# Overlapping the forgetting-attention value projection with the first head's scores: event schedule, probability-tile placement and the marks around them

A Trainium2 kernel in raw Bass, reviewed for correctness before it was run.

## The reference

~~~python
import jax, jax.numpy as jnp
from jax import lax
import numpy as np
D_MODEL = 1024
BATCH = 1
SEQ = 1024
DEPTH = 1
CHUNK = 64
PLE_DIM = 256
HEAD_DIM = 64
SWA_HEADS = 8
SWA_KV_HEADS = 2
SWA_GROUP = SWA_HEADS // SWA_KV_HEADS
WINDOW = 128
SWA_BLOCK = WINDOW
FOX_HEADS = 8
FOX_BLOCK = 128
D_FF = 4 * D_MODEL
N_BRANCH = 2
RMS_EPS = 1e-6
SWA_Q = SWA_HEADS * HEAD_DIM
SWA_KV = SWA_KV_HEADS * HEAD_DIM
FOX_W = FOX_HEADS * HEAD_DIM
GATE_W = N_BRANCH * D_MODEL
SPLIT_POINTS = tuple(np.cumsum([SWA_Q, SWA_KV, SWA_KV, FOX_W, FOX_W, FOX_W, FOX_HEADS]).tolist())
D_IN = SPLIT_POINTS[-1] + GATE_W
def alibi_slopes(n_heads):
    return jnp.asarray(np.array([2.0 ** (-8.0 * (h + 1) / n_heads) for h in range(n_heads)], dtype=np.float32))
def rms_norm(x, g):
    x32 = x.astype(jnp.float32)
    y = x32 * lax.rsqrt(jnp.mean(jnp.square(x32), axis=-1, keepdims=True) + RMS_EPS)
    return (y * g.astype(jnp.float32)).astype(x.dtype)
def sliding_window_attention(q, k, v, sinks):
    B, S = q.shape[0], q.shape[1]
    nb = S // SWA_BLOCK
    SB = SWA_BLOCK
    qb = q.reshape(B, nb, SB, SWA_KV_HEADS, SWA_GROUP, HEAD_DIM)
    kb = k.reshape(B, nb, SB, SWA_KV_HEADS, HEAD_DIM)
    vb = v.reshape(B, nb, SB, SWA_KV_HEADS, HEAD_DIM)
    def band(t):
        prev = jnp.pad(t[:, :-1], ((0, 0), (1, 0), (0, 0), (0, 0), (0, 0)))
        return jnp.concatenate([prev, t], axis=2)
    k_band, v_band = band(kb), band(vb)
    s = jnp.einsum('bnqkgd,bnskd->bnkgqs', qb, k_band).astype(jnp.float32) * (HEAD_DIM ** -0.5)
    qi = jnp.arange(SB)[:, None] + SB
    si = jnp.arange(2 * SB)[None, :]
    chunk_diff = qi // CHUNK - si // CHUNK
    band_ok = (chunk_diff >= 0) & (chunk_diff <= WINDOW // CHUNK)
    real_key = (jnp.arange(nb)[:, None, None] > 0) | (si >= SB)[None]
    mask = band_ok[None] & real_key
    slopes = alibi_slopes(SWA_HEADS).reshape(SWA_KV_HEADS, SWA_GROUP)
    alibi = -slopes[:, :, None, None] * jnp.abs(qi - si).astype(jnp.float32)
    s = jnp.where(mask[None, :, None, None], s + alibi[None, None], -jnp.inf)
    sink = jnp.broadcast_to(sinks.astype(jnp.float32).reshape(SWA_KV_HEADS, SWA_GROUP)[None, None, :, :, None, None],
                            s.shape[:-1] + (1,))
    probs = jax.nn.softmax(jnp.concatenate([s, sink], axis=-1), axis=-1)[..., :-1]
    out = jnp.einsum('bnkgqs,bnskd->bnqkgd', probs.astype(v.dtype), v_band)
    return out.reshape(B, S, SWA_Q)
def forgetting_attention(q, k, v, f_logit):
    B, S = q.shape[0], q.shape[1]
    nb = S // FOX_BLOCK
    log_f = jax.nn.log_sigmoid(f_logit.astype(jnp.float32))
    c = jnp.cumsum(log_f, axis=1)
    c_k = c.transpose(0, 2, 1)
    kh = k.transpose(0, 2, 1, 3)
    vh = v.transpose(0, 2, 1, 3)
    q_blocks = q.reshape(B, nb, FOX_BLOCK, FOX_HEADS, HEAD_DIM).transpose(1, 0, 3, 2, 4)
    c_blocks = c.reshape(B, nb, FOX_BLOCK, FOX_HEADS).transpose(1, 0, 3, 2)
    k_pos = jnp.arange(S)
    scale = HEAD_DIM ** -0.5
    def one_block(args):
        qb, cq, n = args
        s = jnp.einsum('bhqd,bhsd->bhqs', qb, kh).astype(jnp.float32) * scale
        s = s + cq[..., None] - c_k[:, :, None, :]
        q_pos = n * FOX_BLOCK + jnp.arange(FOX_BLOCK)
        s = jnp.where((k_pos[None, :] <= q_pos[:, None])[None, None], s, -jnp.inf)
        probs = jax.nn.softmax(s, axis=-1)
        return jnp.einsum('bhqs,bhsd->bhqd', probs.astype(vh.dtype), vh)
    out = lax.map(one_block, (q_blocks, c_blocks, jnp.arange(nb, dtype=jnp.int32)))
    return out.transpose(1, 0, 3, 2, 4).reshape(B, S, FOX_W)
def first_inputs(seed: int = 0) -> dict:
    key = jax.random.key(seed)
    ks = jax.random.split(key, 18)
    def dense(k, fan_in, fan_out):
        return jax.random.normal(k, (DEPTH, fan_in, fan_out), jnp.float32) * fan_in ** -0.5
    def gain(k, shape):
        return 1.0 + 0.02 * jax.random.normal(k, shape, jnp.float32)
    return {
        "x": jax.random.normal(ks[0], (BATCH, SEQ, D_MODEL), jnp.float32),
        "p": jax.random.normal(ks[1], (DEPTH, BATCH, SEQ, PLE_DIM), jnp.float32),
        "g_mix": gain(ks[2], (DEPTH, D_MODEL)),
        "w_in": dense(ks[3], D_MODEL, D_IN),
        "b_forget": 3.0 + 0.5 * jax.random.normal(ks[4], (DEPTH, FOX_HEADS), jnp.float32),
        "swa_sinks": 0.5 * jax.random.normal(ks[5], (DEPTH, SWA_HEADS), jnp.float32),
        "w_br_swa": dense(ks[6], SWA_Q, D_MODEL),
        "w_br_fox": dense(ks[7], FOX_W, D_MODEL),
        "w_mix_out": dense(ks[8], D_MODEL, D_MODEL),
        "g_mlp": gain(ks[9], (DEPTH, D_MODEL)),
        "w_ff1": dense(ks[10], D_MODEL, D_FF),
        "w_ff2": dense(ks[11], D_FF, D_MODEL),
        "g_ple": gain(ks[12], (DEPTH, D_MODEL)),
        "w_ple_gate": dense(ks[13], D_MODEL, D_MODEL),
        "w_ple_proj": dense(ks[14], PLE_DIM, D_MODEL),
        "g_final": gain(ks[15], (D_MODEL,)),
    }
def first_block(x, p, g_mix, w_in, b_forget, swa_sinks, w_br_swa, w_br_fox, w_mix_out,
              g_mlp, w_ff1, w_ff2, g_ple, w_ple_gate, w_ple_proj, g_final):
    B, S = x.shape[0], x.shape[1]
    h = x
    for i in range(DEPTH):
        u = rms_norm(h, g_mix[i])
        z = u @ w_in[i]
        q_a, k_a, v_a, q_b, k_b, v_b, f_b, gate_logits = jnp.split(z, SPLIT_POINTS, axis=-1)
        y_a = sliding_window_attention(
            q_a.reshape(B, S, SWA_HEADS, HEAD_DIM),
            k_a.reshape(B, S, SWA_KV_HEADS, HEAD_DIM),
            v_a.reshape(B, S, SWA_KV_HEADS, HEAD_DIM),
            swa_sinks[i]) @ w_br_swa[i]
        y_b = forgetting_attention(
            q_b.reshape(B, S, FOX_HEADS, HEAD_DIM),
            k_b.reshape(B, S, FOX_HEADS, HEAD_DIM),
            v_b.reshape(B, S, FOX_HEADS, HEAD_DIM),
            f_b + b_forget[i]) @ w_br_fox[i]
        gates = jax.nn.sigmoid(gate_logits).reshape(B, S, N_BRANCH, D_MODEL)
        mixed = gates[:, :, 0] * y_a + gates[:, :, 1] * y_b
        h = h + mixed @ w_mix_out[i]
        u = rms_norm(h, g_mlp[i])
        h = h + jnp.square(jax.nn.relu(u @ w_ff1[i])) @ w_ff2[i]
        ple_gate = jax.nn.sigmoid(rms_norm(h, g_ple[i]) @ w_ple_gate[i])
        h = h + ple_gate * (p[i] @ w_ple_proj[i])
    return rms_norm(h, g_final)
N_MIXERS = 2
N_POOL_LAYERS = (DEPTH + N_MIXERS - 1) // N_MIXERS
N_GLA_LAYERS = DEPTH // N_MIXERS
POOL_WIDTH = D_MODEL
POOL_WINDOWS = (2, 4, 8, 16)
POOL_GROUPS = len(POOL_WINDOWS)
POOL_GROUP_DIM = POOL_WIDTH // POOL_GROUPS
GLA_HEADS = 4
GLA_KEY_WIDTH = D_MODEL // 2
GLA_VALUE_WIDTH = D_MODEL
GLA_HEAD_K = GLA_KEY_WIDTH // GLA_HEADS
GLA_HEAD_V = GLA_VALUE_WIDTH // GLA_HEADS
GLA_GATE_RANK = 16
GLA_GATE_NORMALIZER = 16.0
GLA_IN_WIDTH = 2 * GLA_KEY_WIDTH + 2 * GLA_VALUE_WIDTH + GLA_GATE_RANK
def rms_norm_2(x, w):
    xf = x.astype(jnp.float32)
    y = xf * lax.rsqrt(jnp.mean(xf * xf, axis=-1, keepdims=True) + RMS_EPS)
    return (y * w.astype(jnp.float32)).astype(x.dtype)
def trailing_mean(u, window):
    seq = u.shape[1]
    cs = jnp.cumsum(u.astype(jnp.float32), axis=1)
    lagged = jnp.pad(cs, ((0, 0), (window, 0), (0, 0)))[:, :seq]
    count = jnp.minimum(jnp.arange(1, seq + 1), window).astype(jnp.float32)
    return ((cs - lagged) / count[None, :, None]).astype(u.dtype)
def pool_mixer(h, in_w, group_w, group_b, scale, out_w):
    b, s, _ = h.shape
    u, gate = jnp.split(h @ in_w, 2, axis=-1)
    ug = u.reshape(b, s, POOL_GROUPS, POOL_GROUP_DIM)
    pooled = jnp.stack([trailing_mean(ug[:, :, g], w) for g, w in enumerate(POOL_WINDOWS)],
                       axis=2) - ug
    mixed = jnp.einsum('bsgc,gcd->bsgd', pooled, group_w) + group_b
    y = mixed.reshape(b, s, POOL_WIDTH) * scale * jax.nn.silu(gate)
    return y @ out_w
def gla_mixer(h, in_w, gk_w, gk_b, head_norm_w, out_w):
    b, s, _ = h.shape
    n_chunks = s // CHUNK
    f32 = jnp.float32
    proj = h @ in_w
    q, k, v, gate, gk_low = jnp.split(
        proj, [GLA_KEY_WIDTH, 2 * GLA_KEY_WIDTH, 2 * GLA_KEY_WIDTH + GLA_VALUE_WIDTH,
               2 * GLA_KEY_WIDTH + 2 * GLA_VALUE_WIDTH], axis=-1)
    log_g = jax.nn.log_sigmoid((gk_low @ gk_w + gk_b).astype(f32)) / GLA_GATE_NORMALIZER
    def to_chunks(t, d):
        return t.astype(f32).reshape(b, n_chunks, CHUNK, GLA_HEADS, d)
    qc = to_chunks(q, GLA_HEAD_K) * (GLA_HEAD_K ** -0.5)
    kc = to_chunks(k, GLA_HEAD_K)
    vc = to_chunks(v, GLA_HEAD_V)
    cum = jnp.cumsum(to_chunks(log_g, GLA_HEAD_K), axis=2)
    cum_last = cum[:, :, -1:]
    e_pos, e_neg = jnp.exp(cum), jnp.exp(-cum)
    fwd = jnp.einsum('bnthk,bnshk->bnhts', qc * e_pos, kc * e_neg)
    bwd = jnp.einsum('bnthk,bnshk->bnhts', qc * e_neg, kc * e_pos)
    idx = jnp.arange(CHUNK)
    lower = idx[:, None] >= idx[None, :]
    scores = jnp.where(lower, fwd, bwd)
    o_intra = jnp.einsum('bnhts,bnshv->bnthv', scores, vc)
    q_dec = qc * e_pos
    k_dec = kc * jnp.exp(cum_last - cum)
    chunk_decay = jnp.exp(cum_last[:, :, 0])
    def step(state, inp):
        q_n, k_n, v_n, d_n = inp
        o_n = jnp.einsum('bthk,bhkv->bthv', q_n, state)
        state = state * d_n[..., None] + jnp.einsum('bthk,bthv->bhkv', k_n, v_n)
        return state, o_n
    xs = (jnp.moveaxis(q_dec, 1, 0), jnp.moveaxis(k_dec, 1, 0),
          jnp.moveaxis(vc, 1, 0), jnp.moveaxis(chunk_decay, 1, 0))
    state0 = jnp.zeros((b, GLA_HEADS, GLA_HEAD_K, GLA_HEAD_V), f32)
    _, o_inter = lax.scan(step, state0, xs)
    o = (o_intra + jnp.moveaxis(o_inter, 0, 1)).reshape(b, s, GLA_HEADS, GLA_HEAD_V)
    o = o * lax.rsqrt(jnp.mean(o * o, axis=-1, keepdims=True) + RMS_EPS) * head_norm_w.astype(f32)
    y = o.reshape(b, s, GLA_VALUE_WIDTH).astype(h.dtype) * jax.nn.silu(gate)
    return y @ out_w
def second_inputs(seed: int = 0) -> dict:
    key = jax.random.key(seed)
    ks = jax.random.split(key, 16)
    nrm = jax.random.normal
    f32 = jnp.float32
    NP, NG = N_POOL_LAYERS, N_GLA_LAYERS
    return {
        "x": nrm(ks[0], (BATCH, SEQ, D_MODEL), f32),
        "norm_w": 1.0 + 0.02 * nrm(ks[1], (DEPTH, D_MODEL), f32),
        "pool_in_w": nrm(ks[2], (NP, D_MODEL, 2 * POOL_WIDTH), f32) * D_MODEL ** -0.5,
        "pool_group_w": nrm(ks[3], (NP, POOL_GROUPS, POOL_GROUP_DIM, POOL_GROUP_DIM), f32) * POOL_GROUP_DIM ** -0.5,
        "pool_group_b": 0.02 * nrm(ks[4], (NP, POOL_GROUPS, POOL_GROUP_DIM), f32),
        "pool_scale": 1.0 + 0.1 * nrm(ks[5], (NP, POOL_WIDTH), f32),
        "pool_out_w": nrm(ks[6], (NP, POOL_WIDTH, D_MODEL), f32) * POOL_WIDTH ** -0.5,
        "gla_in_w": nrm(ks[7], (NG, D_MODEL, GLA_IN_WIDTH), f32) * D_MODEL ** -0.5,
        "gla_gk_w": nrm(ks[8], (NG, GLA_GATE_RANK, GLA_KEY_WIDTH), f32) * GLA_GATE_RANK ** -0.5,
        "gla_gk_b": 0.02 * nrm(ks[9], (NG, GLA_KEY_WIDTH), f32),
        "gla_head_norm_w": 1.0 + 0.02 * nrm(ks[10], (NG, GLA_HEAD_V), f32),
        "gla_out_w": nrm(ks[11], (NG, GLA_VALUE_WIDTH, D_MODEL), f32) * GLA_VALUE_WIDTH ** -0.5,
        "final_norm_w": 1.0 + 0.02 * nrm(ks[12], (D_MODEL,), f32),
    }
def second_block(x, norm_w, pool_in_w, pool_group_w, pool_group_b, pool_scale, pool_out_w,
              gla_in_w, gla_gk_w, gla_gk_b, gla_head_norm_w, gla_out_w, final_norm_w):
    h = x
    for i in range(DEPTH):
        normed = rms_norm_2(h, norm_w[i])
        j = i // N_MIXERS
        if i % N_MIXERS == 0:
            h = h + pool_mixer(normed, pool_in_w[j], pool_group_w[j], pool_group_b[j],
                               pool_scale[j], pool_out_w[j])
        else:
            h = h + gla_mixer(normed, gla_in_w[j], gla_gk_w[j], gla_gk_b[j],
                              gla_head_norm_w[j], gla_out_w[j])
    return rms_norm_2(h, final_norm_w)
def setup_inputs(seed=0):
    out = dict(first_inputs(seed))
    for name, value in second_inputs(seed + 1).items():
        if name != "x":
            out[name + "_2"] = value
    return out
def reference(
    x, p, g_mix, w_in, b_forget, swa_sinks, w_br_swa, w_br_fox, w_mix_out, g_mlp, w_ff1, w_ff2,
    g_ple, w_ple_gate, w_ple_proj, g_final, norm_w_2, pool_in_w_2, pool_group_w_2,
    pool_group_b_2, pool_scale_2, pool_out_w_2, gla_in_w_2, gla_gk_w_2, gla_gk_b_2,
    gla_head_norm_w_2, gla_out_w_2, final_norm_w_2,
):
    x = first_block(
        x, p, g_mix, w_in, b_forget, swa_sinks, w_br_swa, w_br_fox, w_mix_out, g_mlp, w_ff1,
        w_ff2, g_ple, w_ple_gate, w_ple_proj, g_final,
    )
    return second_block(
        x, norm_w_2, pool_in_w_2, pool_group_w_2, pool_group_b_2, pool_scale_2, pool_out_w_2,
        gla_in_w_2, gla_gk_w_2, gla_gk_b_2, gla_head_norm_w_2, gla_out_w_2, final_norm_w_2,
    )
_drawn_inputs = setup_inputs
def setup_inputs(seed=0):
    import zlib
    import numpy as np
    out = dict(_drawn_inputs(seed))
    spreads = {}
    factors = {'g_mix': 7.282,
     'swa_sinks': 8.0,
     'g_mlp': 3.03,
     'g_ple': 8.0,
     'norm_w_2': 4.33,
     'pool_group_b_2': 5.348,
     'final_norm_w_2': 2.831}
    for name, (base, spread) in spreads.items():
        noise = np.random.default_rng([zlib.crc32(name.encode()), seed]).standard_normal(out[name].shape)
        drawn = base * np.exp(spread * noise) if base else spread * noise
        out[name] = __import__('jax').numpy.asarray(drawn.astype(out[name].dtype))
    for name, factor in factors.items():
        out[name] = (out[name] * factor).astype(out[name].dtype)
    return out
~~~

## The kernel before

This version passed the check below.

Parts that the change does not touch are left out, as marked.

~~~python
from contextlib import ExitStack
import numpy as np
import concourse.bass as bass
from concourse import mybir
F32 = mybir.dt.float32
F32R = mybir.dt.float32r
ALU = mybir.AluOpType
ACT = mybir.ActivationFunctionType
AX_X = mybir.AxisListType.X
P = 128
D = 1024
NT = 8
EPS = 1e-6
FAR = 1e38
class Queue:
    def __init__(self, sem):
        self.sem, self.count, self.ops, self.met = sem, 0, [], {}
    def wait(self, *marks):
        for m in marks:
            if m is None:
                continue
            if isinstance(m, list):
# ... lines 23 to 34 left out
    def run(self, eng):
        for fn, sem, n in self.ops:
            if fn is None:
                eng.wait_ge(sem, n)
            elif sem is None:
                fn(eng)
            else:
                fn(eng).then_inc(sem, n)
class DmaSem:
    def __init__(self, sem):
        self.sem, self.count = sem, 0
def build(nc, A, out):
    ctx = ExitStack()
    with ctx:
        def new_sem(name):
            return ctx.enter_context(nc.semaphore(name))
        SIZE = 212832
        arena = ctx.enter_context(nc.sbuf_tensor("arena", [P, SIZE // 4], F32))
# ... lines 53 to 57 left out
        K = 1024
        NRING = 6
        RH = at("RH", 0, [P, NRING, 1024], F32R)
        RAW = at("RAW", 24 * K, [P, NRING, 1024])
        RL = at("RL", 24 * K, [P, NRING, 1024], F32R)
        o = 48 * K
        CST = at("CST", o, [P, 4, 128])
        o += 2048
        INV = at("INV", o, [P, 4, 16])
        o += 256
        SM = at("SM", o, [P, 256])
        o += 1024
        OGB = o
        GB = at("GB", o, [P, D])
        o += 4096
        OH = o
        H = at("H", OH, [P, NT, D])
        OU = OH + 32 * K
        UH = at("UH", OU, [P, NT, D], F32R)
        UL = at("UL", OU + 32 * K, [P, NT, D], F32R)
        OX = OU + 64 * K
        ident, causal, tri, ones = (CST[:, i, :] for i in range(4))
        PS = ctx.enter_context(nc.psum_tensor("PS", [P, 8, 512], F32))
# ... lines 81 to 110 left out
        gates_d = nc.dram_tensor("gates_scratch", [16, P, D], F32, kind="Internal").ap()
        h2_d = nc.dram_tensor("h2_scratch", [P, NT, D], F32, kind="Internal").ap()
# ... lines 113 to 189 left out
        turn, held = [0], []
        def banks(n):
            got = []
            while len(got) < n:
# ... lines 194 to 196 left out
            return got
        def products(groups, ks, order="kout", release=(), between=None):
            if order == "seq" and not release:
                split_all_but(0)
# ... lines 201 to 232 left out
            return ends
        def bank(b, n=512):
            return PS[:, b, 0:n]
        u_ready = [None] * NT
        def by_columns(slab, j, half, b, hi=None, lo=None, ready=None, cols=(0, 512)):
# ... lines 238 to 243 left out
            return (PS[:, b, cols[0]:cols[1]], b, operands)
        def by_tokens(slab, t, b, c0=0, c1=512, hi=None, lo=None, ready=None, o_ap=None):
            hi, lo = hi or UH, lo or UL
            def operands(k):
# ... lines 248 to 253 left out
        XS = [at(f"XT{i}", OX + 4096 * i, [P, D]) for i in range(NT)]
# ... lines 255 to 320 left out
        VB = at("VB", OH, [P, 8, NT, P], F32R)
        KD = at("KD", OX, [P, 2, 2, D], F32R)
        VA = at("VA", OX + 16 * K, [P, NT, 2, P], F32R)
        QS = at("QS", OH, [P, 4, D], F32R)
        STG = [at(f"STG{i}", OX + 40 * K + 4096 * i, [P, 2, 512], F32R) for i in range(4)]
        GST = [at(f"GST{i}", OX + 32 * K + 2048 * i, [P, 512]) for i in range(2)]
        BIAS = at("BIAS", OX + 48 * K, [P, 8, 256])
        FT = at("FT", OX + 24 * K, [P, 6, 64])
        CT = at("CT", OX + 26 * K, [P, P])
        cn_d = nc.dram_tensor("cn_scratch", [64, P], F32, kind="Internal").ap()
        qa_d, qb_d, kb_d = (nc.dram_tensor(f"{n}_scratch", [4, 2, P, D], F32, kind="Internal").ap()
# ... lines 332 to 334 left out
        def spill(dst, scale, done):
# ... lines 336 to 345 left out
            return evac
        def first_half_first(slab, between, evac):
            for hf in range(2):
                bs = banks(4)
# ... lines 350 to 382 left out
        F = small(64)
# ... lines 384 to 422 left out
        C = small(64)
# ... lines 424 to 472 left out
        T = [at(f"T{i}", OH + (16 + 4 * i) * K, [P, D]) for i in range(2)]
        PRH, PRL = (at(f"PR{n}", OH + (24 + 4 * i) * K, [P, 2, 512], F32R) for i, n in enumerate("HL"))
        OA = [at("OA0", OX + 24 * K, [P, 2, D]), at("OA1", OX + 40 * K, [P, 2, D])]
        TMP = [at(f"TMP{i}", OGB + 2048 * i, [P, 512]) for i in range(2)]
# ... lines 477 to 507 left out
        events = []
        def plan(when, fn, *args):
            events.append((when, len(events), fn, args))
        mx, nm, es, den = (F[:, 16 * i:16 * i + 16] for i in range(4))
        scored, windows = {}, []
        class Window:
            def __init__(self, i, g, n):
# ... lines 515 to 521 left out
                self.t_before, self.pr_before = [windows[i - n] if i >= n else None for n in (2, 1)]
                windows.append(self)
            def scores(self, r):
                g, n, b = self.g, self.n, 4 + r
                s0 = P * self.tiles[0]
                pe.wait(freed[b], kd_done, qs_ready[g])
                for x in range(2):
                    for part in range(2):
                        self.end = pe.do(lambda e, a=2 * r + x, x=x, part=part: e.matmul(
                            PS[:, b, 256 * x:256 * x + 256], QS[:, a, P * n:P * n + P],
                            KD[:, g, part, s0:s0 + 256], start=(part == 0), stop=(part == 1)),
                                         signal=(x == 1 and part == 1))
            def bias(self, r):
                i, g, w, tv, b = self.i, self.g, self.w, self.tv, 4 + r
                t_free = self.t_before.turned[self.t_before.last] if self.t_before else None
                for x in range(2):
                    a = 2 * r + x
                    c = 4 * (i % 4) + a
                    self.top = freed[b] = scored[i] = dve.do(lambda e, a=a, x=x, c=c: e.tensor_tensor_reduce(
                        tv[:, a, :], PS[:, b, 256 * x:256 * x + w], BIAS[:, 4 * g + a, 256 - w:256],
                        1.0, -FAR, ALU.add, ALU.max, mx[:, c:c + 1]), self.end, bias_ready, t_free, x_read,
                                                             c_done)
            def maximum(self):
                sk, q = snk[:, 4 * self.g:4 * self.g + 4], self.q
                m = dve.do(lambda e: e.tensor_tensor(mx[:, q], mx[:, q], sk, ALU.max), self.top, sc_ready)
                self.shift = pool.do(lambda e: e.tensor_scalar(nm[:, q], mx[:, q], -1.0, None, ALU.mult), m)
                self.sink = pool.do(lambda e: e.tensor_tensor(es[:, q], sk, mx[:, q], ALU.subtract), m)
            def probs(self, r):
                tv, q = self.tv, self.q
                if r == 0:
                    self.summed.append(act.do(lambda e: e.activation(es[:, q], es[:, q], ACT.Exp), self.sink))
                for a in (2 * r, 2 * r + 1):
                    c = 4 * (self.i % 4) + a
                    m = act.do(lambda e, a=a, c=c: e.activation(tv[:, a, :], tv[:, a, :], ACT.Exp, bias=nm[:, c:c + 1],
                                                                accum_out=den[:, c:c + 1]), self.shift)
                self.summed.append(m)
            def inverse(self):
                q = self.q
                d = dve.do(lambda e: e.tensor_tensor(den[:, q], den[:, q], es[:, q], ALU.add), self.summed)
                self.rden = dve.do(lambda e: e.reciprocal(den[:, q], den[:, q]), d)
            def norm(self):
                tv, q, w = self.tv, self.q, self.w
                self.normed = pool.do(lambda e: e.tensor_tensor(tv, tv, den[:, q].unsqueeze(2).to_broadcast([P, 4, w]),
                                                                ALU.mult), self.rden, self.summed)
            def turn(self, k):
                self.turned[k] = transposes(6, [self.tv[:, a, P * k:P * k + P] for a in range(4)], self.normed)
            def split_high(self, k):
# ... lines 569 to 573 left out
            def values(self, k):
# ... lines 575 to 578 left out
                for part, pr in enumerate((PRH, PRL)):
                    m = pe.do(lambda e, pr=pr, part=part: e.matmul(
                        bank(b), VA[:, tile, g, :], pr[:, k, :], start=(k == 0 and part == 0),
                        stop=(k == last and part == 1)), signal=(part == 1))
                self.valued[k] = m
                if k == last:
                    dst = OA[g][:, :, P * self.n:P * self.n + P]
                    view = lambda r: (lambda v: v.rearrange("p (j r c) -> p j r c", j=2, r=2)[:, :, r, :])
                    self.sum = Sum(b, (view(0), dst), (view(1), dst), m)
            def schedule(self, at):
                for r in range(2):
                    plan(at, self.scores, r)
                    plan(at + 1, self.bias, r)
                    plan(at + 2 + r, self.probs, r)
                plan(at + 1, self.maximum)
                plan(at + 4, self.inverse)
                plan(at + 4, self.norm)
                for k in range(self.last + 1):
                    plan(at + 8.5 + 2.75 * k, self.turn, k)
                    plan(at + 8.5 + 2.75 * k, self.split_high, k)
                    plan(at + 8.5 + 2.75 * k, self.split_low, k)
                    plan(at + 10.5 + 2.5 * k, self.values, k)
                plan(at + 14.5, lambda: self.sum.act())
                plan(at + 14.5, lambda: self.sum.dve(oa_free[self.g]))
                if self.i == NT - 1:
                    plan(at + 2, lambda: load_qs(1, scored[self.i]))
        gst_ds = [dsem(f"gst{i}") for i in range(2)]
        gate_stored = {}
        stored = [None] * 2
        for g in range(2):
            for n in range(NT):
                Window(NT * g + n, g, n).schedule(10 + 6.75 * (NT * g + n) + 1.5 * g)
        events.sort(key=lambda v: v[:2])
        steps = [0]
        def due(until):
            while events and events[0][0] <= until:
                _, _, fn, args = events.pop(0)
                fn(*args)
        def step():
            due(steps[0])
            steps[0] += 1
        for s in range(4):
            for j in range(4):
                bs = [2 * (j % 2), 2 * (j % 2) + 1]
                ends = products([by_columns(S_gt[s], j, h, bs[h]) for h in range(2)], range(8), "kout",
                                release=[S_gt[s]] if j == 3 else (), between={k: step for k in range(8)})
                for h in range(2):
                    g = GST[h][:, :]
                    freed[bs[h]] = m = act.do(lambda e, g=g, b=bs[h]: e.activation(g, bank(b), ACT.Copy), ends[h], stored[h])
                    gate_stored[4 * s + j, h] = stored[h] = dma(gates_d[4 * s + j, :, 512 * h:512 * h + 512], g,
                                                                gst_ds[h], m)
        due(1000)
        window_end = [(pe.sem, pe.count), (dve.sem, dve.count)]
        QK = [(at(f"Q{n}", oq, [P, D], F32R), at(f"K{n}", ok, [P, 2, D], F32R)) for n, oq, ok in (
            ("E", OX + 32 * K, OU + 56 * K), ("O", OU, OU + 4 * K), ("F", OX + 4 * K, OX + 8 * K))]
        NC = [at(f"NC{n}", on, [P, D]) for n, on in (("E", OU + 36 * K), ("O", OX + 48 * K), ("F", OX + 52 * K))]
        BAND, EYE = at("BAND", OX + 36 * K, [P, 3 * P], F32R), at("EYE", OX + 38 * K, [P, P], F32R)
        for dst, src in ((EYE[:, :], ident), (BAND[:, P:2 * P], causal)):
            act.do(lambda e, dst=dst, src=src: e.activation(dst, src, ACT.Copy), c_ready)
        for k, v in ((0, 0.0), (2, -FAR)):
            band_done = act.do(lambda e, k=k, v=v: e.activation(BAND[:, P * k:P * k + P], causal, ACT.Copy,
                                                                 bias=v, scale=0.0), c_ready)
        nc_ds = [dsem(f"nc{i}") for i in range(3)]
        qk_ds = [dsem(f"qk{i}") for i in range(3)]
        nc_in, qk_ready = {}, {}
        nc_read, qk_read = [None, window_end, window_end], [[stored], None, window_end]
        cn_v = cn_d.rearrange("(t h) c -> h t c", h=8)
        def place(h):
            return h % 2 if h else 2
        def fox_load_qk(h):
            i, j, r = place(h), h // 2, h % 2
            own = slice(64 * r, 64 * r + 64)
            marks = out_of(qb_out, j) + out_of(kb_out, j) + [qk_read[i], free_u if h else None]
            q, k = QK[i]
            stack(q, qb_d, j, r, qk_ds[i], marks)
            for part in range(2):
                for half in (slice(0, 64), slice(64, P)):
                    qk_ready[h] = dma(k[half, part, :].bitcast(F32), kb_d[j, part, own, :], qk_ds[i], marks)
        def fox_load_c(h):
            i = place(h)
            nc_in[h] = dma(NC[i].rearrange("p (t c) -> p t c", t=NT), cn_v[h].partition_broadcast(P),
                           nc_ds[i], cn_out, nc_read[i], free_u if h else None)
        free_u = None
        fox_load_qk(0)
        fox_load_c(0)
        vb_done = {}
        for t0 in (0, 4):
            bs = banks(4)
            ends = products([by_tokens(S_vb, t0 + n, bs[n]) for n in range(4)], range(8), "kout",
                            release=[S_vb] if t0 else ())
            for n in range(4):
                t, b = t0 + n, bs[n]
                v = bank(b).rearrange("p (h c) -> p h c", h=8)
                m = act.do(lambda e, t=t, v=v: e.activation(VB[:, :, t, 0:64], v, ACT.Copy), ends[n], window_end)
                freed[b] = vb_done[t] = dve.do(lambda e, t=t, v=v: e.tensor_tensor(
                    VB[:, :, t, 64:P], v, VB[:, :, t, 0:64].bitcast(F32), ALU.subtract), m)
        free_u = (pe.sem, pe.count)
        fox_load_qk(1)
        fox_load_c(1)
        OT = OU + 16 * K
        PFH, PFL = (at(f"PF{n}", OU + 40 * K + 8 * K * i, [P, 4, 512], F32R) for i, n in enumerate("HL"))
        n_turns, forgets, pf_valued = [0], {}, {}
        OB = at("OB", OX, [P, 4, D])
        ob_free = [window_end, free_u]
        FTILE = {(3, 0): 0, (3, 1): 4, (2, 0): 16, (2, 1): 8, (1, 0): 12, (1, 1): 14, (0, 0): 11, (0, 1): 19}
        TF = {k: at(f"TF{k[0]}{k[1]}", OT + v * K, [P, 256 * (k[0] + 1)]) for k, v in FTILE.items()}
        TF[5, 0], TF[5, 1] = (at(f"TF5{i}", OX + (16 + 4 * i) * K, [P, D]) for i in range(2))
        TF[4, 0], TF[4, 1] = (at(f"TF4{i}", (OX + 52 * K, OU + 12 * K)[i], [P, 768]) for i in range(2))
        fmx, fnm, fden = (small(8) for _ in range(3))
        class Forget:
            def __init__(self, i, h, u):
                self.i, self.h, self.u = i, h, u
                self.n = 256 * (u + 1)
                self.nb = 1 if u < 2 else 2
                self.slot = u + 2 if u >= 2 and h % 2 else u
                self.tiles = [TF[self.slot, par][:, :] for par in range(2)]
                self.turns = list(range(n_turns[0], n_turns[0] + u + 1))
                n_turns[0] += u + 1
                self.turned, self.high, self.low = {}, {}, {}
                self.before = forgets.get((h - (2 if u >= 2 else 1), u))
                forgets[h, u] = self
                self.end, self.top, self.shift, self.summed, self.rden, self.normed = ([None, None] for _ in range(6))
            def cols(self, par):
                c = 2 * (self.i % 4)
                return slice(c + par, c + par + 1) if self.u == 3 else slice(c, c + 2)
            def scores(self, par):
                h, u, n, nb, x = self.h, self.u, self.n, self.nb, place(self.h)
                q, kk = QK[x]
                w = n // nb
                t, sb = 2 * u + par, 2 * par
                pe.wait(freed[sb], freed[sb + 1], qk_ready[h])
                for ch in range(nb):
                    for part in range(2):
                        pe.do(lambda e, ch=ch, part=part: e.matmul(
                            PS[:, sb + ch, 0:w], q[:, P * t:P * t + P], kk[:, part, w * ch:w * ch + w],
                            start=(part == 0), stop=(part == 1 and ch < nb - 1)), signal=False)
                self.end[par] = qk_read[x] = pe.do(lambda e: e.matmul(
                    PS[:, sb + nb - 1, w - 256:w], EYE[:, :], BAND[:, P - P * par:3 * P - P * par], start=False, stop=True),
                                                   band_done)
            def bias(self, par):
                u, n, nb, x, sb = self.u, self.n, self.nb, place(self.h), 2 * par
                c = 2 * (self.i % 4) + par
                s = PS[:, sb:sb + nb, 0:n // nb]
                tv = self.tiles[par].rearrange("p (b c) -> p b c", b=nb)
                kv = NC[x][:, 0:n].rearrange("p (b c) -> p b c", b=nb)
                if self.before:
                    t_free = self.before.turned[self.before.u]
                else:
                    t_free = [window_end, nc_read[2] if self.slot == 4 else None]
                self.top[par] = freed[sb] = freed[sb + 1] = nc_read[x] = dve.do(lambda e: e.tensor_tensor_reduce(
                    tv, s, kv, 1.0, -FAR, ALU.add, ALU.max, fmx[:, c:c + 1]), self.end[par], nc_in[self.h], t_free, free_u)
            def maximum(self, par):
                cc, t = self.cols(par), 2 * self.u
                cq = C3[:, t + par:t + par + 1, self.h] if self.u == 3 else C3[:, t:t + 2, self.h]
                m = pool.do(lambda e: e.tensor_tensor(fmx[:, cc], fmx[:, cc], cq, ALU.add), self.top, c_done)
                m = pool.do(lambda e: e.tensor_tensor(fnm[:, cc], cq, fmx[:, cc], ALU.subtract), m)
                self.shift = [m if x == par or self.u < 3 else self.shift[x] for x in range(2)]
            def probs(self, par):
                c, tv = 2 * (self.i % 4) + par, self.tiles[par]
                self.summed[par] = act.do(lambda e: e.activation(tv, tv, ACT.Exp, bias=fnm[:, c:c + 1],
                                                                 accum_out=fden[:, c:c + 1]), self.shift[par])
            def inverse(self, par):
                cc = self.cols(par)
                m = dve.do(lambda e: e.reciprocal(fden[:, cc], fden[:, cc]), self.summed)
                self.rden = [m if x == par or self.u < 3 else self.rden[x] for x in range(2)]
            def norm(self, par):
                c, tv, n = 2 * (self.i % 4) + par, self.tiles[par], self.n
                self.normed[par] = pool.do(lambda e: e.tensor_tensor(tv, tv, fden[:, c:c + 1].to_broadcast([P, n]),
                                                                     ALU.mult), self.rden[par], self.summed[par])
            def turn(self, k):
                self.turned[k] = transposes(
                    4 + self.turns[k] % 2,
                    [self.tiles[par][:, P * x:P * x + P] for x in (2 * k, 2 * k + 1) for par in range(2)], self.normed)
            def split_high(self, k):
                m = self.turns[k]
                self.high[k] = high_part(4 + m % 2, PFH[:, m % 4, :], 512, self.turned[k],
                                         pf_valued[m - 4] if m >= 4 else free_u)
            def split_low(self, k):
                m = self.turns[k]
                self.low[k] = low_part(4 + m % 2, PFL[:, m % 4, :], PFH[:, m % 4, :], 512, self.high[k])
            def values(self, k):
                h, u, b, slot = self.h, self.u, 6 + self.i % 2, self.turns[k] % 4
                if k == 0:
                    pe.wait(freed[b])
                last = 2 * u + 1
                for x in (2 * k, 2 * k + 1):
                    pe.wait(self.low[k], vb_done[x])
                    for part, pr in enumerate((PFH, PFL)):
                        m = pe.do(lambda e, x=x, pr=pr, part=part: e.matmul(
                            PS[:, b, 0:256], VB[:, h, x, :], pr[:, slot, 256 * (x % 2):256 * (x % 2) + 256],
                            start=(x == 0 and part == 0), stop=(x == last and part == 1)), signal=(part == 1))
                pf_valued[self.turns[k]] = m
                if k == u:
                    part = (lambda v: v[:, 0:256], OB[:, h // 2, 256 * u:256 * u + 256])
                    self.sum = Sum(b, None if h % 2 else part, part if h % 2 else None, m)
                    vb_read[h] = m
            def schedule(self, at):
                u = self.u
                score = ((1.75, 2.75), (1, 2.25), (1.25, 2), (2.25, 4))[u]
                for par in range(2):
                    top = at + (score[par] if u == 3 else score[1]) + 1.5
                    plan(at + score[par], self.scores, par)
                    plan(at + score[par] + 1.5, self.bias, par)
                    if u == 3 or par:
                        plan(top, self.maximum, par)
                    late = par if u < 3 else 0
                    plan(top + 1.75 + late, self.probs, par)
                    if u == 3 or par:
                        plan(top + 2.5 + late, self.inverse, par)
                top = at + score[1] + 1.5
                for par in range(2):
                    plan(at + score[par] + 4 if u == 3 else top + 3.5 + 1.25 * par, self.norm, par)
                for k in range(u + 1):
                    plan(at + k + 10.75, self.turn, k)
                    plan(at + k + 11.75, self.split_high, k)
                    plan(at + k + 12.5, self.split_low, k)
                    plan(at + k + 14.75, self.values, k)
                plan(at + u + 15.75, lambda: self.sum.act())
                plan(at + u + 16.25, lambda: self.sum.dve(ob_free, qk_read[2], nc_read[2]))
                if u == 0:
                    plan(at + 17.5, split_out, self.h // 4, self.h % 4, 0)
                    plan(at + 19.5, split_out, self.h // 4, self.h % 4, 1)
                if u == 0 and self.h < 6:
                    plan(at + 3, fox_load_qk, self.h + 2)
                    plan(at + 4.5, fox_load_c, self.h + 2)
        OAH, OBH = (at(n, OH + 16 * K * i, [P, 4, D], F32R) for i, n in enumerate(("OAH", "OBH")))
        OBL = at("OBL", OX, [P, 4, D], F32R)
        OAL = [at("OAL0", OX + 24 * K, [P, 2, D], F32R), at("OAL1", OX + 40 * K, [P, 2, D], F32R)]
        low = {1: [OBL[:, j, :] for j in range(4)], 0: [OAL[j // 2][:, j % 2, :] for j in range(4)]}
        ot_ready, vb_read = {}, {}
        def split_out(br, j, half):
            d = slice(512 * half, 512 * half + 512)
            src = OB[:, j, d] if br else OA[j // 2][:, j % 2, d]
            hi, lo = (OBH if br else OAH)[:, j, d], low[br][j][:, d]
            summed_up = (dve.sem, dve.count)
            a = act.do(lambda e: e.activation(hi, src, ACT.Copy), summed_up, vb_read[4 + j if br else j])
            q = dve if br and j == 3 else pool
            ot_ready[br, j, half] = q.do(lambda e: e.tensor_tensor(lo, src, hi.bitcast(F32), ALU.subtract), a)
        for h in range(8):
            for u, past in ((3, 0), (2, 4), (1, 7), (0, 9)):
                Forget(4 * h + 3 - u, h, u).schedule(10 * h + past)
        events.sort(key=lambda v: v[:2])
        def of_branch(br, slab, j, hf, b):
            d = slice(512 * hf, 512 * hf + 512)
            def operands(k):
                return slab.at(k, P * j, P * j + P), ((OBH if br else OAH)[:, k, d], low[br][k][:, d]), \
                    [split_done[slab.load_of(k)], ot_ready[br, k, hf]]
            return (bank(b), b, operands)
        due(83.5)
        steps[0] = 83.5
        def step_last():
            steps[0] += 1.25
            due(steps[0])
        turn[0] = 0
        bs_first = banks(4)
        first_ends = [products([of_branch(0, S_y[0][1], 0, hf, bs_first[hf])], range(4), "kout",
                               between={k: step_last for k in range(4)})[0] for hf in range(2)]
        due(1000)
        pe_mark = (pe.sem, pe.count)
        attn_end = [(dve.sem, dve.count), (act.sem, act.count), (pool.sem, pool.count)]
        G = [at(f"G{i}", OX + 16 * K + 4096 * i, [P, 2, 512]) for i in range(2)]
        Y = [at(f"Y{i}", OX + 48 * K + 4096 * i, [P, 2, 512]) for i in range(2)]
        g_in_ds = [dsem("g_in0"), dsem("g_in1")]
        g_read, y_read = [attn_end + [pe_mark]] * 2, [attn_end + [pe_mark]] * 2
        mix_ready = {}
        def fetch_gates(i):
            if i >= 16:
                return None
            j, hf = i // 2, i % 2
            dma(G[i % 2][:, 0, :], gates_d[j, :, 512 * hf:512 * hf + 512], g_in_ds[i % 2], gate_stored[j, hf], g_read[i % 2])
            return dma(G[i % 2][:, 1, :], gates_d[8 + j, :, 512 * hf:512 * hf + 512], g_in_ds[i % 2],
                       gate_stored[8 + j, hf], g_read[i % 2])
        g_in = {0: fetch_gates(0), 1: fetch_gates(1)}
        y_end = None
        added = {}
        def into_u(j, hf):
            y, d = Y[hf][:, 0, :], slice(512 * hf, 512 * hf + 512)
            m = act.do(lambda e: e.activation(UH[:, j, d], y, ACT.Copy), added[j, hf], pe_mark, attn_end)
            mix_ready[j, hf] = y_read[hf] = dve.do(lambda e: e.tensor_tensor(
                UL[:, j, d], y, UH[:, j, d].bitcast(F32), ALU.subtract), m, pe_mark)
        def gate_values(i):
            g = G[i % 2][:, :, :]
            g_in[i] = act.do(lambda e: e.activation(g, g, ACT.Sigmoid), g_in[i])
        for j in range(8):
            bs = banks(4) if j else bs_first
            sf, sa = S_y[j // 4]
            jj = j % 4
# ... lines 866 to 868 left out
            for br, slab in ((1, sf), (0, sa)) if j else ((1, sf),):
                ends[2 * br:2 * br + 2] = products([of_branch(br, slab, jj, hf, bs[2 * br + hf]) for hf in range(2)], range(4),
                                 "kout", release=[slab] if jj == 3 else ())
            for hf in range(2):
                gate_values(2 * j + hf)
            y_end = ends[1]
            for hf in range(2):
                i = 2 * j + hf
                q = i % 2
                ba, bb = bs[hf], bs[2 + hf]
                freed[ba] = m1 = dve.do(lambda e, q=q, ba=ba: e.tensor_tensor(Y[q][:, 0, :], bank(ba), G[q][:, 0, :], ALU.mult),
                                        ends[hf], g_in[i], y_read[q])
                freed[bb] = m2 = dve.do(lambda e, q=q, bb=bb: e.tensor_tensor(Y[q][:, 1, :], bank(bb), G[q][:, 1, :], ALU.mult),
                                        ends[2 + hf], g_in[i])
                g_read[q] = m2
# ... lines 884 to 891 left out
        def add_to_h(t, c, b, mark, *marks):
            d = slice(512 * c, 512 * c + 512)
            freed[b] = dve.do(lambda e: e.tensor_tensor(H[:, t, d], bank(b), H[:, t, d], ALU.add), mark, *marks)
            return freed[b]
        def into_h(slabs, operands_of, then):
            for c in range(2):
                for t0 in (0, 4):
                    bs = banks(4)
                    if c == 0:
                        ends = products([operands_of(slabs[c], t0 + n, bs[n]) for n in range(4)], range(8), "kout",
                                        release=[slabs[c]] if t0 else ())
                        for n in range(4):
                            h_done[t0 + n] = add_to_h(t0 + n, c, bs[n], ends[n], h_done[t0 + n])
                        continue
                    for n in range(4):
                        t = t0 + n
                        end, = products([operands_of(slabs[c], t, bs[n])], range(8), "seq",
                                        release=[slabs[c]] if t == NT - 1 else ())
                        h_done[t] = add_to_h(t, c, bs[n], end, h_done[t])
                        then(t, end)
        u_free = {}
        XS = [at(f"XS{i}", OX + 48 * K + 4096 * i, [P, D]) for i in range(2)]
        xs_read = list(y_read)
        SQ = at("SQ", OX + 12 * K, [P, D])
# ... lines 916 to 921 left out
        def norm_mlp(t, end):
            u_free[t] = end
            norm_step(t, GB[:, :], gb_ready)
        into_h(S_mx, lambda s, t, b: by_tokens(s, t, b, ready=lambda k, t: mix_ready[k, t // 4]), norm_mlp)
        def fifth_and(gain, ready):
            to_u(5, u_free[5])
            norm(7, H[:, 7, :], gain, ready)
        HH, HL = (at(f"HID{n}", OX + 16 * K * i, [P, 4, D], F32R) for i, n in enumerate("HL"))
        R = [at(f"R{i}", OX + 32 * K + 2048 * i, [P, 512]) for i in range(2)]
# ... lines 931 to 933 left out
        PST = at("PST", OX + 40 * K, [P, NT, 256])
        p_in = dma(PST[:, :, :], p_v, dsem("p_in"), y_end)
        def squared_relu(j, hf, b, end):
            i = n_r[0] % 2
            n_r[0] += 1
            d = slice(512 * hf, 512 * hf + 512)
            freed[b] = m = dve.do(lambda e: e.tensor_scalar(R[i][:, :], bank(b), 0.0, None, ALU.max), end, r_read[i],
                                  y_end)
            a = act.do(lambda e: e.activation(HH[:, j, d], R[i][:, :], ACT.Square), m, hid_free)
            s = pool.do(lambda e: e.tensor_tensor(R2[i][:, :], R[i][:, :], R[i][:, :], ALU.mult), m, r_read[i])
            hid_ready[j, hf] = r_read[i] = dve.do(lambda e: e.tensor_tensor(
                HL[:, j, d], R2[i][:, :], HH[:, j, d].bitcast(F32), ALU.subtract), a, s, hid_free)
        last_f1 = None
        gbp_ready = None
# ... lines 948 to 951 left out
        PTH, PTL = (at(f"PLE{n}", OX + (32 + 8 * i) * K, [P, 2, D], F32R) for i, n in enumerate("HL"))
        pt_done = {}
        def ple_operand():
            parts = list(zip([(j, hf) for j in range(2) for hf in range(2)], banks(4)))
            for (j, hf), b in parts:
                pe.wait(freed[b], p_in)
# ... lines 958 to 960 left out
            for (j, hf), b in parts:
                d = slice(512 * hf, 512 * hf + 512)
                a = act.do(lambda e, b=b, j=j, d=d: e.activation(PTH[:, j, d], bank(b), ACT.Copy), end, r_read)
                freed[b] = pt_done[j, hf] = dve.do(lambda e, b=b, j=j, d=d: e.tensor_tensor(
                    PTL[:, j, d], bank(b), PTH[:, j, d].bitcast(F32), ALU.subtract), a)
        for c in range(8):
            s1, s2a, s2b = S_ff[c]
# ... lines 968 to 970 left out
            else:
                for j0 in (0, 2):
                    bs = banks(4)
                    gr = [(j, hf) for j in (j0, j0 + 1) for hf in range(2)]
                    ends = products([by_columns(s1, j, hf, bs[n]) for n, (j, hf) in enumerate(gr)], range(8), "kout",
                                    release=[s1] if j0 else ())
                    last_f1 = ends[-1]
                    for n, (j, hf) in enumerate(gr):
# ... lines 979 to 981 left out
            for cc, s2 in ((0, s2a), (1, s2b)):
                for t0 in (0, 4):
                    bs = banks(4)
                    op = lambda t, b: by_tokens(s2, t, b, hi=HH, lo=HL, ready=lambda k, t: hid_ready[k, t // 4])
                    rel = [s2] if t0 else ()
                    if c == 7 and cc == 1:
                        for n in range(4):
# ... lines 989 to 1001 left out
        SG = [at(f"SG{i}", OX + 2048 * i, [P, 512]) for i in range(4)]
# ... lines 1003 to 1065 left out
        YH = [at(f"YH{i}", (OH, OX)[i], [P, 4, D], F32R) for i in range(2)]
        YL = [at(f"YL{i}", (OH, OX)[i] + 16 * K, [P, 4, D], F32R) for i in range(2)]
        YF = [at(f"YF{i}", (OH, OX)[i] + 16 * K, [P, 4, D]) for i in range(2)]
        PLH, PLL = (at(f"PL{n}", OX + 32 * K + 8 * K * i, [P, 2, D], F32R) for i, n in enumerate("HL"))
# ... lines 1070 to 1115 left out
        for g in range(4):
            su, sg, sw = S_pi[g]
            gr = [(j, hf) for j in range(2) for hf in range(2)]
            if g == 0:
# ... lines 1120 to 1122 left out
                def fifth():
                    to_u(5, u_free[5])
                    final_second(7)
                    h_free.append(h_read[7])
                def part(slab, bank_of, marks, which, between=None, release=(), cols=(0, 512)):
                    got = products([by_columns(slab, j, hf, bank_of[2 * j + hf], cols=cols) for j, hf in which], range(8), "kout",
                                   release=release, between=between)
# ... lines 1130 to 1159 left out
        RES = [at(f"RES{i}", OU + 32 * K + 4096 * i, [P, D]) for i in range(4)]
# ... lines 1161 to 1216 left out
_INS = ["x", "p", "g_mix", "w_in", "b_forget", "swa_sinks", "w_br_swa", "w_br_fox", "w_mix_out", "g_mlp", "w_ff1",
# ... lines 1218 to 1235 left out
def kernel(**inputs):
# ... lines 1237 to 1247 left out
    for key, a in arrays.items():
        args[key[3:]] = nc.dram_tensor(key, a.shape, mybir.dt.from_np(a.dtype), kind="ExternalInput").ap()
    out = nc.dram_tensor("out_0", (1, 1024, D), F32, kind="ExternalOutput").ap()
# ... lines 1251 to 1254 left out
~~~

## The change

The change moves the projection that fills `VB` below the planning of the forgetting-attention heads. The score, bias and softmax steps of head 0 can then run between the matmuls of the projection's second half. The norm operand `UH`/`UL` is still being read in that phase, so head 0's two widest probability tiles move out of that region: slot 5 for `u == 3` and a new slot 6 for `u == 2`. Later heads shift by two schedule units, `split_out` is spread out, and `free_u` is taken once the projection has been issued.

~~~diff
--- before.py
+++ after.py
@@ -661,37 +661,25 @@
         free_u = None
         fox_load_qk(0)
         fox_load_c(0)
         vb_done = {}
-        for t0 in (0, 4):
-            bs = banks(4)
-            ends = products([by_tokens(S_vb, t0 + n, bs[n]) for n in range(4)], range(8), "kout",
-                            release=[S_vb] if t0 else ())
-            for n in range(4):
-                t, b = t0 + n, bs[n]
-                v = bank(b).rearrange("p (h c) -> p h c", h=8)
-                m = act.do(lambda e, t=t, v=v: e.activation(VB[:, :, t, 0:64], v, ACT.Copy), ends[n], window_end)
-                freed[b] = vb_done[t] = dve.do(lambda e, t=t, v=v: e.tensor_tensor(
-                    VB[:, :, t, 64:P], v, VB[:, :, t, 0:64].bitcast(F32), ALU.subtract), m)
-        free_u = (pe.sem, pe.count)
-        fox_load_qk(1)
-        fox_load_c(1)
         OT = OU + 16 * K
         PFH, PFL = (at(f"PF{n}", OU + 40 * K + 8 * K * i, [P, 4, 512], F32R) for i, n in enumerate("HL"))
         n_turns, forgets, pf_valued = [0], {}, {}
         OB = at("OB", OX, [P, 4, D])
-        ob_free = [window_end, free_u]
+        ob_free = [window_end]
         FTILE = {(3, 0): 0, (3, 1): 4, (2, 0): 16, (2, 1): 8, (1, 0): 12, (1, 1): 14, (0, 0): 11, (0, 1): 19}
         TF = {k: at(f"TF{k[0]}{k[1]}", OT + v * K, [P, 256 * (k[0] + 1)]) for k, v in FTILE.items()}
         TF[5, 0], TF[5, 1] = (at(f"TF5{i}", OX + (16 + 4 * i) * K, [P, D]) for i in range(2))
+        TF[6, 0], TF[6, 1] = (at(f"TF6{i}", OX + (0, 32 * K)[i], [P, 768]) for i in range(2))
         TF[4, 0], TF[4, 1] = (at(f"TF4{i}", (OX + 52 * K, OU + 12 * K)[i], [P, 768]) for i in range(2))
         fmx, fnm, fden = (small(8) for _ in range(3))
         class Forget:
             def __init__(self, i, h, u):
                 self.i, self.h, self.u = i, h, u
                 self.n = 256 * (u + 1)
                 self.nb = 1 if u < 2 else 2
-                self.slot = u + 2 if u >= 2 and h % 2 else u
+                self.slot = u + 2 if u == 3 and h % 2 == 0 or u == 2 and h % 2 else 6 if u == 2 and h == 0 else u
                 self.tiles = [TF[self.slot, par][:, :] for par in range(2)]
                 self.turns = list(range(n_turns[0], n_turns[0] + u + 1))
                 n_turns[0] += u + 1
                 self.turned, self.high, self.low = {}, {}, {}
@@ -723,9 +711,9 @@
                 kv = NC[x][:, 0:n].rearrange("p (b c) -> p b c", b=nb)
                 if self.before:
                     t_free = self.before.turned[self.before.u]
                 else:
-                    t_free = [window_end, nc_read[2] if self.slot == 4 else None]
+                    t_free = [window_end, stored if self.slot == 6 else None, nc_read[2] if self.slot == 4 else None]
                 self.top[par] = freed[sb] = freed[sb + 1] = nc_read[x] = dve.do(lambda e: e.tensor_tensor_reduce(
                     tv, s, kv, 1.0, -FAR, ALU.add, ALU.max, fmx[:, c:c + 1]), self.end[par], nc_in[self.h], t_free, free_u)
             def maximum(self, par):
                 cc, t = self.cols(par), 2 * self.u
@@ -795,10 +783,10 @@
                     plan(at + k + 14.75, self.values, k)
                 plan(at + u + 15.75, lambda: self.sum.act())
                 plan(at + u + 16.25, lambda: self.sum.dve(ob_free, qk_read[2], nc_read[2]))
                 if u == 0:
-                    plan(at + 17.5, split_out, self.h // 4, self.h % 4, 0)
-                    plan(at + 19.5, split_out, self.h // 4, self.h % 4, 1)
+                    plan(at + 18, split_out, self.h // 4, self.h % 4, 0)
+                    plan(at + 24, split_out, self.h // 4, self.h % 4, 1)
                 if u == 0 and self.h < 6:
                     plan(at + 3, fox_load_qk, self.h + 2)
                     plan(at + 4.5, fox_load_c, self.h + 2)
         OAH, OBH = (at(n, OH + 16 * K * i, [P, 4, D], F32R) for i, n in enumerate(("OAH", "OBH")))
@@ -815,18 +803,37 @@
             q = dve if br and j == 3 else pool
             ot_ready[br, j, half] = q.do(lambda e: e.tensor_tensor(lo, src, hi.bitcast(F32), ALU.subtract), a)
         for h in range(8):
             for u, past in ((3, 0), (2, 4), (1, 7), (0, 9)):
-                Forget(4 * h + 3 - u, h, u).schedule(10 * h + past)
+                Forget(4 * h + 3 - u, h, u).schedule(10 * h + past + (2 if h else 0))
         events.sort(key=lambda v: v[:2])
+        def step_first():
+            steps[0] += 9 / 8
+            due(steps[0])
+        steps[0] = 0
+        turn[0] = 0
+        for t0 in (0, 4):
+            bs = banks(4)
+            ends = products([by_tokens(S_vb, t0 + n, bs[n]) for n in range(4)], range(8), "kout",
+                            release=[S_vb] if t0 else (), between={k: step_first for k in range(8)} if t0 else None)
+            for n in range(4):
+                t, b = t0 + n, bs[n]
+                v = bank(b).rearrange("p (h c) -> p h c", h=8)
+                m = act.do(lambda e, t=t, v=v: e.activation(VB[:, :, t, 0:64], v, ACT.Copy), ends[n], window_end)
+                freed[b] = vb_done[t] = dve.do(lambda e, t=t, v=v: e.tensor_tensor(
+                    VB[:, :, t, 64:P], v, VB[:, :, t, 0:64].bitcast(F32), ALU.subtract), m)
+        free_u = (pe.sem, pe.count)
+        ob_free.append(free_u)
+        fox_load_qk(1)
+        fox_load_c(1)
         def of_branch(br, slab, j, hf, b):
             d = slice(512 * hf, 512 * hf + 512)
             def operands(k):
                 return slab.at(k, P * j, P * j + P), ((OBH if br else OAH)[:, k, d], low[br][k][:, d]), \
                     [split_done[slab.load_of(k)], ot_ready[br, k, hf]]
             return (bank(b), b, operands)
-        due(83.5)
-        steps[0] = 83.5
+        due(85.5)
+        steps[0] = 85.5
         def step_last():
             steps[0] += 1.25
             due(steps[0])
         turn[0] = 0
~~~

## The check

The check is the build for the chip, then a run in the instruction-level simulator with its race detector on. The run must end, and the outputs must be finite and agree with the reference within bounds. The ways it can end:

A. it passes
B. a data race: two accesses to the same memory (SBUF, PSUM or DRAM) that nothing orders, a PSUM bank conflict among them
C. a semaphore race: a wait that different increments can meet, or an increment or clear that is not ordered with a wait and can change what the wait sees
D. deadlock or hang: instructions wait on each other for ever, whether the build finds the cycle, the simulator stops, or the run times out
E. NaN or inf turns up in an output or on the way
F. wrong values: finite, but they differ from the reference by more than the check allows
G. a read of memory that was never written or still holds another tile's data, or an access out of bounds
H. the build refuses the kernel: no space, an operand or instruction that the hardware rules do not allow, or a check of the builder such as low-precision accumulation
I. the chip stops the program with an error

## The review, before the run

**Early events against `UH`/`UL`.** The eight calls of `step_first` advance `steps[0]` to 9. Events at or before 9 are therefore emitted while `free_u` is still None.
- For head 0 these are: `u=3` scores 2.25 and 4, biases 3.75 and 5.5; `u=2` scores 5.25 and 6, biases 6.75 and 7.5; the maxima; the `u=3` probs, inverse and norm steps due by then; and the `u=1` score at 8.
- The first bias that writes into the U region is `u=1` at 9.5, emitted after `free_u = (pe.sem, pe.count)`. Safe.
- `PFH`/`PFL` are first written after 10.75. Safe.

**PSUM banks.** With `turn[0] = 0`, the first projection half takes banks 0–3 and the second takes 4–7. Head 0's scores use `sb = 2 * par`, which is banks 0–3, and wait on `freed[sb]` from the first half's DVE subtraction. Transposes (4, 5) and values (6, 7) come later and wait on `freed`. Each score follows the bias that frees its bank (5.25 after 3.75, 6 after 5.5, 8 after 6.75). No wait cycle appears.

**Slot 5 at OX+16K..24K.** It lies over `VA`, whose last PE reads are covered by `window_end`. Safe.

**Slots 2 and 3 in later heads.** For `h=2, u=2`, `before` is the slot-6 object, but slot 2 has had no earlier fox user, and the bias also waits on `free_u`. Head 1's slot 3 waits on `window_end` and `free_u`. Safe.

**`TF[6, 0]` at OX..OX+3K.**
- Before it: `KD` occupies this space and is covered by `window_end`.
- After it: `OB[:, 0, :]` takes the same bytes. The `u=3` sum writes bytes 3K..4K, which is disjoint. The `u=2`, `u=1` and `u=0` sums wait on PE value matmuls issued after the `u=2` transposes. Safe.

**`TF[6, 1]` at OX+32K..35K.** This is the least trustworthy place.
- The earlier tenant, `GST`, is handled by `stored if self.slot == 6`.
- The later tenant is the "E" query buffer: `("E", OX + 32 * K, OU + 56 * K)`, 4 KiB per partition, so OX+32K..36K. It contains the whole tile.
- `place(2)` is 0, so `fox_load_qk(2)` writes that buffer by DMA. It is planned by head 0's `u=0` object at `at + 3` = 12.
- Its marks are `out_of(qb_out, j) + out_of(kb_out, j) + [qk_read[i], free_u if h else None]`.
- `qk_read[0]` is still `[stored]`, because head 0's scores update only `qk_read[2]`.
- `free_u` covers the projection and the scores woven into it.

The life of `TF[6, 1]` (`at` = 4, `top` = 7.5) is:
- bias writes it at 7.5;
- Exp rewrites it at 10.25;
- the Pool norm rewrites it at 12.25;
- the PE transposes read it at 14.75, 15.75 and 16.75.

The norm and the transposes are emitted after the DMA at 12. No mark taken at 12 can refer to them, whichever queue issues the DMA. In the other direction, `norm` waits only on `rden` and `summed`, and `turn` only on `normed` plus its bank, so neither waits on `qk_ready[2]`. Nothing orders the DMA write against the norm's read and write or the transposes' reads.

The overlap is also likely in time. The DMA may start once `free_u` is met, while Exp, norm and three transposes remain. Columns 0..767 of head 2's query would then land on head 0's probabilities. The old code put this tile in slot 2 in the U region, so the "E" buffer had only `GST` to wait for.

**`split_out` at +18 and +24.** It still follows the sums and `vb_read`. Branch 0's last half falls at 65, before `due(85.5)`. Branch 1's rest is drained by `due(1000)`. Safe.

**Other letters.** `ob_free.append(free_u)` runs before any sum is emitted. Shapes, dtypes and arena bounds are unchanged in kind. The arithmetic is the same.

A 2%, B 91%, C 1%, D 2%, E 0.5%, F 2%, G 1%, H 0.4%, I 0.1%

Forecast: B

## The result

The version failed with a data race.

~~~text
RaceCondition: Single-core race (core 0)
WRITE(QE_88) without proper synchronization with prior op WRITE(TF61_113) which is Pool instruction #82, but this WRITE is only synchronized with Pool instructions through #72. The current op is SDMA packets on HWDGE queue of SP (qSPDynamicHW) engines 0,1,2,3,4,5,6,7,8,9,10,11,12,13,14,15 (#147 on engine 0).
Prior Instruction I-14962 :  PL TensorTensor wait:S[done_act]>=292 out=[dt.float32@TF61_113_set:[[768, 128], [1, 768]]] in=[dt.float32@TF61_113_set:[[768, 128], [1, 768]], dt.float32@SM_54_set+204:[[256, 128], [0, 768]]] op=AluOpType.mult  update:S[done_pool]++1
Current Instruction I-413 :  SP DMACopy wait:S[gst1]>=256 out=[dt.float32@QE_88_set:[[1024, 64], [1, 1024]]] in=[dt.float32@qb_scratch_set+262144:[[1024, 64], [1, 1024]]] queue=qSPDynamicHW mode=Copy oob_is_err=True cce_op=AluOpType.bypass single_packet=False ant_dge_precooked=False  update:S[qk0]+=16
~~~

## The repair

A later version passed the same check. Against the failing version:

~~~diff
--- before.py
+++ after.py
@@ -642,19 +642,20 @@
         qk_ds = [dsem(f"qk{i}") for i in range(3)]
         nc_in, qk_ready = {}, {}
         nc_read, qk_read = [None, window_end, window_end], [[stored], None, window_end]
         cn_v = cn_d.rearrange("(t h) c -> h t c", h=8)
         def place(h):
             return h % 2 if h else 2
         def fox_load_qk(h):
             i, j, r = place(h), h // 2, h % 2
             own = slice(64 * r, 64 * r + 64)
-            marks = out_of(qb_out, j) + out_of(kb_out, j) + [qk_read[i], free_u if h else None]
+            marks = out_of(qb_out, j) + out_of(kb_out, j) + [qk_read[i], free_u if h else None,
+                                                             forgets[0, 2].turned[2] if h == 2 else None]
             q, k = QK[i]
             stack(q, qb_d, j, r, qk_ds[i], marks)
             for part in range(2):
                 for half in (slice(0, 64), slice(64, P)):
                     qk_ready[h] = dma(k[half, part, :].bitcast(F32), kb_d[j, part, own, :], qk_ds[i], marks)
         def fox_load_c(h):
             i = place(h)
             nc_in[h] = dma(NC[i].rearrange("p (t c) -> p t c", t=NT), cn_v[h].partition_broadcast(P),
                            nc_ds[i], cn_out, nc_read[i], free_u if h else None)
@@ -781,19 +782,19 @@
                     plan(at + k + 11.75, self.split_high, k)
                     plan(at + k + 12.5, self.split_low, k)
                     plan(at + k + 14.75, self.values, k)
                 plan(at + u + 15.75, lambda: self.sum.act())
                 plan(at + u + 16.25, lambda: self.sum.dve(ob_free, qk_read[2], nc_read[2]))
                 if u == 0:
                     plan(at + 18, split_out, self.h // 4, self.h % 4, 0)
                     plan(at + 24, split_out, self.h // 4, self.h % 4, 1)
                 if u == 0 and self.h < 6:
-                    plan(at + 3, fox_load_qk, self.h + 2)
+                    plan(at + (3 if self.h else 8), fox_load_qk, self.h + 2)
                     plan(at + 4.5, fox_load_c, self.h + 2)
         OAH, OBH = (at(n, OH + 16 * K * i, [P, 4, D], F32R) for i, n in enumerate(("OAH", "OBH")))
         OBL = at("OBL", OX, [P, 4, D], F32R)
         OAL = [at("OAL0", OX + 24 * K, [P, 2, D], F32R), at("OAL1", OX + 40 * K, [P, 2, D], F32R)]
         low = {1: [OBL[:, j, :] for j in range(4)], 0: [OAL[j // 2][:, j % 2, :] for j in range(4)]}
         ot_ready, vb_read = {}, {}
         def split_out(br, j, half):
             d = slice(512 * half, 512 * half + 512)
             src = OB[:, j, d] if br else OA[j // 2][:, j % 2, d]
~~~

## Which parts matter

Each of these was run through the same check:

- only the part of the repair at lines 790 to 790 (from `plan(at + 3, fox_load_qk, self.h + 2)`) of the failing version: failed with a data race, as before

## Why

**The shared bytes.** The change adds `TF[6, 0], TF[6, 1] = (at(f"TF6{i}", OX + (0, 32 * K)[i], [P, 768]) for i in range(2))`. `TF61` therefore covers OX+32K to OX+35K in each partition. The query buffer "E" was already there: `("E", OX + 32 * K, OU + 56 * K)` gives `QE` 4 KiB from OX+32K, so all of `TF61` lies inside it. Before the change, head 0's `u == 2` tile used slot 2 in the U region, and the bytes of `QE` only had to be handed over from `GST`.

**The order of emission.** The slot rule gives slot 6 only to `u == 2 and h == 0`, which is planned with `at` = 4 and `top` = 7.5.
- The Pool norm of `par` 1 falls at 7.5 + 3.5 + 1.25 = 12.25.
- The transposes fall at 14.75, 15.75 and 16.75.
- Head 0's `u == 0` object has `at` = 9, and `plan(at + 3, fox_load_qk, self.h + 2)` puts `fox_load_qk(2)` at 12.

The load is emitted before the norm and the transposes, so no mark it takes can name them.

**The marks.** They are `out_of(qb_out, j) + out_of(kb_out, j) + [qk_read[i], free_u if h else None]`. `place(2)` is 0, and `qk_read[0]` is still `[stored]`, because head 0's scores update `qk_read[2]`. `free_u` is a PE count taken when the projection ends, before these events.

**The message.** The source offset 262144 is 1 × 2 × 128 × 1024, which is `j` = 1. With `QE` as the target this is head 2. The wait `S[gst1]>=256` is the old tenant's: 16 stores for one half, at 16 each. The prior write is the Pool multiply on `TF61`, which is `norm`. It is Pool #82, while the DMA is ordered only through Pool #72.

**The repair.** The mark `forgets[0, 2].turned[2] if h == 2 else None` makes the load wait for the tile's last transposes. `turn` waits for `self.normed`, so this mark also orders the Pool norm, and through it the earlier writes of the tile. It is the same idiom as `t_free = self.before.turned[self.before.u]`, and it is a real ordering.

The second line, `plan(at + (3 if self.h else 8), fox_load_qk, self.h + 2)`, moves the load to 17, after 16.75. Alone it cures nothing: the run with only that line failed with a data race as before, since later emission on another queue is not a wait.

The move is still needed by the mark. At 12, `turned` has no entry 2, so by reading the code the lookup would raise `KeyError` (mark alone not run). Head 2's first scores fall at 22 + 2.25 = 24.25, so 17 is still ahead of them. The repair has no unrelated lines.

**Not settled.** The report stops at the norm, so it does not show whether head 2's query would have landed before the transposes read the tile. The full message of the partial run is not shown.

## On a chip

It could do harm on a chip. The Trainium skill's page "Trainium Architecture — The Big Picture" says that engines run in parallel and meet only through semaphores, and by the code nothing holds this DMA back until the transposes have read `TF61`, so head 2's query could replace head 0's probabilities, or a late norm could spoil the query. Whether the timing on silicon would let it happen is not shown.

## The review in hindsight

The review was right, and it named the pair that the tool reported. What decided it was taking the later tenant of each new tile as well as the earlier one. It set `fox_load_qk(2)` at 12 against the norm at 12.25 and the transposes up to 16.75, and it found `qk_read[0]` still equal to `[stored]`.

Its weak step is the timing: "The DMA may start once `free_u` is met, while Exp, norm and three transposes remain." The DMA has other waits besides `free_u`, and the report lists the norm as the prior operation, so in the simulated run the norm came before the DMA's write. The claim that the query "would then land on head 0's probabilities" is likewise not shown. The lack of ordering, on which the forecast rested, did not need either.

## What to carry to other kernels

When a buffer moves to a new address, list the earlier and the later tenant of those bytes, and find a wait for both handovers. Here the change guarded the handover from `GST` and left the one to `QE` without a mark.
In a builder like this one, where a mark is a count taken at emission, a mark names work already emitted, so compare the emission place of the overwriting DMA with that of the last reader. Emitting the DMA later without a wait does not order it after work on other engines: the run of that part alone still failed with a data race.
